# A change to a kernel

A Trainium2 kernel in raw Bass. Each change is traced through the code before it is run; then its result is given, and at the end why.

## The inputs

From the reference program:

~~~python
D_MODEL = 1024
BATCH = 1
SEQ = 256
DEPTH = 2
GRID_W = 64
CTX_LEN = 256
N_MIXERS = 4
Q_BLOCK = 128
CHUNK = 64
ROPE_THETA = 10000.0
NORM_EPS = 1e-6
N_MOD = 9
D_FF = 2816
DIFF_HEADS = 8
DIFF_HEAD_DIM = D_MODEL // DIFF_HEADS // 2
RET_HEADS = 4
RET_KEY_DIM = D_MODEL // RET_HEADS
RET_VAL_DIM = 2 * D_MODEL // RET_HEADS
HGRN_EXPAND = 128
HGRN_HEADS = D_MODEL // HGRN_EXPAND
HGRN_KEY_DIM = HGRN_EXPAND
HGRN_VAL_DIM = D_MODEL // HGRN_HEADS
GQA_HEAD_DIM = 128
GQA_Q_HEADS = D_MODEL // GQA_HEAD_DIM
GQA_KV_HEADS = 2
GQA_GROUP = GQA_Q_HEADS // GQA_KV_HEADS
kernel_name = "hybrid_interleaved_diffusion_trunk"
_drawn_inputs = setup_inputs
def setup_inputs(seed: int = 0) -> dict:
    key = jax.random.key(seed)
    ks = jax.random.split(key, 32)
    D, F = D_MODEL, D_FF
    cnt = [len(range(m, DEPTH, N_MIXERS)) for m in range(N_MIXERS)]
    nA, nB, nC, nD = cnt
    def nrm(i, shape, scale):
        return jax.random.normal(ks[i], shape, jnp.float32) * scale
    gqa_in = D + 2 * GQA_KV_HEADS * GQA_HEAD_DIM
    return {
        "x": nrm(0, (BATCH, SEQ, D), 1.0),
        "c": nrm(1, (BATCH, D), 1.0),
        "ctx": nrm(2, (BATCH, CTX_LEN, D), 1.0),
        "c_ctx": nrm(3, (D,), 1.0),
        "mod_w": nrm(4, (DEPTH, D, N_MOD * D), 0.5 * D ** -0.5),
        "mod_b": nrm(5, (DEPTH, N_MOD * D), 0.02),
        "ffn1_w13": nrm(6, (DEPTH, D, 2 * F), D ** -0.5),
        "ffn1_w2": nrm(7, (DEPTH, F, D), F ** -0.5),
        "ffn2_w13": nrm(8, (DEPTH, D, 2 * F), D ** -0.5),
        "ffn2_w2": nrm(9, (DEPTH, F, D), F ** -0.5),
        "diff_w_in": nrm(10, (nA, D, 3 * D), D ** -0.5),
        "diff_w_out": nrm(11, (nA, D, D), D ** -0.5),
        "diff_lambda": nrm(12, (nA, 4, DIFF_HEAD_DIM), 0.1),
        "diff_subln_g": 1.0 + nrm(13, (nA, 2 * DIFF_HEAD_DIM), 0.02),
        "ret_w_in": nrm(14, (nB, D, 6 * D), D ** -0.5),
        "ret_w_out": nrm(15, (nB, 2 * D, D), (2 * D) ** -0.5),
        "ret_decay_exp": 5.0 + jnp.arange(RET_HEADS, dtype=jnp.float32) + nrm(16, (nB, 2, RET_HEADS), 0.1),
        "hgrn_w_in": nrm(17, (nC, D, 5 * D), D ** -0.5),
        "hgrn_w_out": nrm(18, (nC, D, D), D ** -0.5),
        "hgrn_lb_logits": nrm(19, (DEPTH, D), 0.1),
        "hgrn_norm_g": 1.0 + nrm(20, (nC, HGRN_VAL_DIM), 0.02),
        "gqa_w_in": nrm(21, (nD, D, gqa_in), D ** -0.5),
        "gqa_w_out": nrm(22, (nD, D, D), D ** -0.5),
        "gqa_q_norm_g": 1.0 + nrm(23, (nD, GQA_HEAD_DIM), 0.02),
        "gqa_k_norm_g": 1.0 + nrm(24, (nD, GQA_HEAD_DIM), 0.02),
        "final_norm_g": 1.0 + nrm(25, (D,), 0.02),
    }
def setup_inputs(seed=0):
    import zlib
    import numpy as np
    out = dict(_drawn_inputs(seed))
    spreads = {}
    factors = {'diff_lambda': 3.766, 'diff_subln_g': 8.0, 'final_norm_g': 2.808}
    for name, (base, spread) in spreads.items():
        noise = np.random.default_rng([zlib.crc32(name.encode()), seed]).standard_normal(out[name].shape)
        drawn = base * np.exp(spread * noise) if base else spread * noise
        out[name] = __import__('jax').numpy.asarray(drawn.astype(out[name].dtype))
    for name, factor in factors.items():
        out[name] = (out[name] * factor).astype(out[name].dtype)
    return out
~~~

## The kernel

This version passes the check below. Parts that the changes do not touch are left out, as marked.

~~~python
from contextlib import ExitStack
import concourse.bass as bass
from concourse import mybir
import numpy as np
ALU = mybir.AluOpType
ACT = mybir.ActivationFunctionType
AX = mybir.AxisListType
F32 = mybir.dt.float32
F32R = mybir.dt.float32r
P = 128
D = 1024
DT = D // P
LAT = 256
CTX = 256
TOK = LAT + CTX
TT = TOK // P
F = 2816
FT = F // P
DEPTH = 2
# ... lines 20 to 23 left out
GRID_W = 64
THETA = 10000.0
CW = 256
W2_ROWS = (6, 5, 6, 5)
UP_PAIRS = F // CW
DH = 8
DD = 64
# ... lines 31 to 40 stand in the diff
UNITS = DEPTH * MODT // 2
START_UNITS = 2 * DT // 2
START_ROW_SHIFTS = ()
START_ROWS = [(part, d) for d in range(DT) for part in ("scale", "shift") if part == "scale" or d in START_ROW_SHIFTS]
START_MADE = [("shift", d) for d in range(DT) if d not in START_ROW_SHIFTS]
UNIT_STEPS = 4
PIECE = DT * CW // 2
UP_UNITS = 2 * UP_PAIRS - 1
G_STEPS = 18
def rope_rows(n_tokens, head_dim):
    nq = head_dim // 4
    t = np.arange(n_tokens, dtype=np.float32)
    row, col = np.floor(t / GRID_W).astype(np.float32), np.mod(t, GRID_W).astype(np.float32)
# ... lines 54 to 78 left out
def plan():
    phases = []
    at = dict(q=0, sa=0, sb=0, n=0, x=0, u=0, xh=0, nm=0, st=0, sq=0, fold=0, half=0, xp=0, unit=START_UNITS, fa=0)
    def add(kind, q=0, s=0, sa=0, sb=0, n=0, x=0, u=0, **kw):
# ... lines 83 to 96 left out
    for L in range(DEPTH):
        last = L == DEPTH - 1
# ... lines 99 to 119 left out
    for before, ph in zip(phases, phases[1:]):
# ... lines 121 to 126 left out
def row(t, i):
    if isinstance(i, int):
        return t[:, i, :]
    return t[:, bass.ds(i, 1), :].rearrange("p a b -> p (a b)")
def trunk(nc, tokens, columns, cond_rows, row_params, mod_start, mod_rows, f1_w13, f1_w2, f2_w13, f2_w2,
# ... lines 132 to 136 left out
    with ExitStack() as stack:
        def sb(name, shape, dt=F32, where=stack):
            return where.enter_context(nc.sbuf_tensor(name, shape, dt))
        def sem(name):
            return stack.enter_context(nc.semaphore(name))
        hT = sb("hT", [P, DT, TOK])
        xh = sb("xh", [P, DT, TOK], F32R)
        xl = sb("xl", [P, DT, TOK], F32R)
        raw = sb("raw", [P, 4, PIECE])
        cond_row = raw[:, 2:4, :]
        wh = sb("wh", [P, 2, 8, CW], F32R)
        wl = sb("wl", [P, 2, 8, CW], F32R)
        tmp = sb("tmp", [P, 5, TOK])
# ... lines 150 to 162 left out
        modw = sb("modw", [P, 2 * DT * P])
        modw_slot = modw[:].rearrange("p (s k) -> p s k", s=2)
        later, earlier, twice = (modw[:, n * 2 * LAT:(n + 1) * 2 * LAT].rearrange("p (k t) -> p k t", k=2)
                                 for n in range(3))
        ex_odd = modw[:].rearrange("p (b j t) -> p b j t", b=2, j=2)
        with ExitStack() as g:
            uh = sb("uh", [P, FT, TOK], F32R, where=g)
            ul = sb("ul", [P, FT, TOK], F32R, where=g)
        with ExitStack() as g:
# ... lines 172 to 177 stand in the diff
        extra_hi, extra_lo = (flat(uh[:, a:a + 4, :]).rearrange("p (k c) -> p k c", c=CW) for a in (4, 8))
        region = sb("region", [P, 2 * FT * TOK])
        taken = [0]
        def part(*shape, at=None):
            a = taken[0] if at is None else at
            n = int(np.prod(shape))
            taken[0] = a + n
            assert taken[0] <= 2 * FT * TOK
            names = "abcd"[:len(shape)]
            flat = region[:, a:a + n]
            if len(shape) == 1:
                return flat
            return flat.rearrange(f"p ({' '.join(names)}) -> p {' '.join(names)}",
                                  **{k: v for k, v in zip(names[1:], shape[1:])})
# ... lines 192 to 195 left out
        start_w = {tile: (part(DT, P) if tile in START_MADE else part(D))
                   for d in range(DT) for tile in (("shift", d), ("scale", d))}
        start_sq = [part(TOK) for _ in range(DT)]
        start_end = taken[0] - DT * TOK
# ... lines 200 to 202 left out
            return region[:, a:a + D], region[:, a + D:a + 2 * D]
        qk = part(2 * DH, TOK, at=0)
        vd = part(TT, D)
# ... lines 206 to 212 stand in the diff
        rroped = part(2, 2, LAT, at=taken[0] - TT * LAT)
        qr = part(DT, LAT)
        kr = part(DT, TOK)
        orawr = part(2 * D // P, LAT, at=taken[0] - DT * TOK)
        ylast = part(DT, LAT, at=0)
# ... lines 218 to 223 left out
        lam2, lam_e, neglam, subg = cols(2), cols(2), cols(1), cols(1)
# ... lines 225 to 230 left out
        pt = stack.enter_context(nc.psum_tensor("pt", [P, 8, TOK], F32))
        SUM, BC = 7, 6
        raw_landed = [sem(f"raw_landed{n}") for n in range(4)]
        hi_ready = sem("hi_ready")
        lo_ready = sem("lo_ready")
        chunk_done = sem("chunk_done")
        first_tile_done = [sem("first_tile_done0"), sem("first_tile_done1")]
        half_done, sq_folded = sem("half_done"), sem("sq_folded")
        evac = [sem("evac0"), sem("evac1")]
# ... lines 240 to 262 left out
        rope_landed, swapped, rope_terms, roped = (sem("rope_landed"), sem("swapped"), sem("rope_terms"),
                                                   sem("roped"))
# ... lines 265 to 268 left out
        pv_done, o_squared = sem("pv_done"), sem("o_squared")
        hvar_ready, hrstd_ready = sem("hvar_ready"), sem("hrstd_ready")
        o_scaled, o_turned, o_hi = sem("o_scaled"), sem("o_turned"), sem("o_hi")
# ... lines 272 to 328 left out
        def _(sp):
# ... lines 330 to 366 left out
            for ph in phases:
# ... lines 368 to 381 left out
                elif kind in ("diff_qk", "diff_v", "ret_q", "ret_k", "ret_mix", "ret_gate"):
                    w, col0, count = {"diff_qk": (diff_w_in, 0, 4), "diff_v": (diff_w_in, 2 * D, 2),
# ... lines 384 to 411 left out
        def _(pool):
# ... lines 413 to 421 left out
            def add(ph, e, T):
# ... lines 423 to 425 left out
                nc.gpsimd.tensor_tensor(ssq[:, 0:T], ssq[:, 0:T], tmp[:, e % 2, 0:T], ALU.add).then_inc(sq_added, 1)
            for ph in phases:
# ... lines 428 to 436 left out
                if ph.get("units"):
# ... lines 438 to 444 left out
                    if kind == "up" and ph["L"] == 0 and ph["f"] == 2:
                        pool.wait_ge(probs_turned, V)
                    if u0 == START_UNITS:
                        pool.wait_ge(lo_ready, 4)
                    for e in range(2):
                        fetch(u0, e, u0 // (MODT // 2))
                    for L in range(DEPTH):
                        a = max(u0 + 1, L * MODT // 2)
                        b = min(u0 + ph["units"], (L + 1) * MODT // 2)
                        if a < b:
                            with pool.Fori(a, b) as u:
# ... lines 456 to 465 stand in the diff
                if kind == "down":
                    clear(ph)
                    for e in range(POOLED):
                        add(ph, e, ph["T"])
                elif kind == "diff_attn":
                    for h in range(DH):
                        pool.wait_ge(hvar_ready, h + 1)
                        cut = slice(TT * h, TT * (h + 1))
                        nc.gpsimd.tensor_tensor(hrstd[:, cut], hvar[:, cut], nhalf.to_broadcast([P, TT]), ALU.pow).then_inc(hrstd_ready, 1)
# ... lines 475 to 485 left out
        def _(act):
# ... lines 487 to 489 left out
            def split(pair, s, rows=DT, late=False, pieces=(0, 1)):
                act.wait_ge(chunk_done, 2 * pair + s - 1)
                for p in pieces:
                    part_rows, k0 = halves_of(rows)[p], p * halves_of(rows)[0]
                    slot = raw_slot(late, s, p)
                    act.wait_ge(raw_landed[slot], 16 * raw_count(late, pair, s))
                    nc.scalar.copy(flat(wh[:, s, k0:k0 + part_rows]), raw[:, slot, 0:part_rows * CW]).then_inc(hi_ready, 1)
            def tile_done(set_use, s, t, n):
                if t == 0:
                    act.wait_ge(first_tile_done[s], set_use + 1)
                else:
                    act.wait_ge(chunk_done, n + 1)
            def square(d, cut):
                nc.scalar.activation(tmp[:, d % 2, cut], hT[:, d, cut], ACT.Square).then_inc(sq_ready, 1)
            def half_squares(ph, half):
                before = ph["before"]
                for t in range(2):
                    act.wait_ge(evac[half], 2 * (before[("sa", "sb")[half]] + 2 - half) + t + 1)
                    act.wait_ge(sq_added, (1 + POOLED) * (ph["n"] - 1) + POOLED + t)
                    square(POOLED + t, slice(half * LAT, (half + 1) * LAT))
            def copy_out(ph, dst, T, i, s, factor=1.0):
                for t in range(2):
                    tile_done((ph["sa"], ph["sb"])[s] + i, s, t, 2 * (ph["q"] + i) + s)
                    nc.scalar.activation(row(dst, 4 * i + 2 * s + t)[:, 0:T], pt[:, 2 * s + t, 0:T], ACT.Copy,
                                         scale=factor).then_inc(evac[s], 1)
                split(ph["q"] + i + 1, s, late=is_late(ph))
            def exps(u, b):
                nk = TOK if u % 2 == 0 else CTX
                act.wait_ge(shifted, 2 * u + b + 1)
                if u >= 2:
                    act.wait_ge(probs_turned, 2 * (u - 2) + b + 1)
                for j in range(2):
                    nc.scalar.activation(ex(u, b)[:, j, 0:nk], pt[:, 2 * b + j, 0:nk], ACT.Exp,
                                         bias=shift[:, 2 * b + j:2 * b + j + 1],
                                         accum_out=masses(u, b)[:, j:j + 1]).then_inc(exped, 1)
# ... lines 525 to 531 left out
            def decay_exps(h):
                act.wait_ge(dec_sum, h + 1)
                nc.scalar.activation(dec[:, h % 2, 0:2], dec[:, h % 2, 0:2], ACT.Exp).then_inc(dec_exp, 1)
                for k in range(2):
                    nc.scalar.activation(dec[:, h % 2, 2 + k], gap, ACT.Exp, scale=lgam[:, h:h + 1],
                                         bias=bias_f[:, 2 * h + k:2 * h + k + 1]).then_inc(dec_exp, 1)
                    nc.scalar.activation(tmp[:, 2 + h % 2, k * LAT:(k + 1) * LAT], gap, ACT.Exp,
                                         scale=nlgam[:, RH + h:RH + h + 1],
# ... lines 540 to 560 left out
            for n_ph, ph in enumerate(phases):
# ... lines 562 to 613 left out
                elif kind == "up":
# ... lines 615 to 618 left out
                    def pair(i):
# ... lines 620 to 632 left out
                        for t in range(2):
                            if T == LAT:
                                act.wait_ge(u_made, 2 * i + t + 1)
                            else:
                                act.wait_ge(evac[1], 2 * (s0[1] + i) + t + 1)
                            nc.scalar.copy(row(uh, 2 * i + t)[:, 0:T], tmp[:, 2 + t, 0:T]).then_inc(u_hi_done, 1)
# ... lines 639 to 642 left out
                elif kind == "down":
                    nc_, n = len(ph["rows"]), ph["n"]
                    for m in range(4 * nc_):
                        j, e = divmod(m, nc_)
                        if e == nc_ - 1 and not (ph["split"] and j == 3):
                            for t in range(2):
                                act.wait_ge(evac[j % 2], 2 * (s0[j % 2] + j // 2) + t + 1)
# ... lines 650 to 653 left out
                elif kind in ("diff_qk", "ret_q", "ret_k"):
                    dst, T = {"diff_qk": (qk, TOK), "ret_q": (qr, LAT), "ret_k": (kr, TOK)}[kind]
# ... lines 656 to 672 left out
                    if kind == "diff_qk":
                        with act.Fori(0, 2) as i:
                            for s in range(2):
                                copy_out(ph, dst, T, i, s, factor=DD ** -0.5)
                    with act.Fori(2, 4) as i:
# ... lines 678 to 698 stand in the diff
                        act.wait_ge(probs_turned, 2 * u + b + 1)
                        if u >= 2:
# ... lines 701 to 727 stand in the diff
                        nc.scalar.copy(yhl[:, 2 * b:2 * b + 2, 0:LAT],
                                       pt[:, b, :].rearrange("p (d t) -> p d t", d=2)).then_inc(y_hi, 1)
                    def square_r(h):
# ... lines 731 to 733 left out
                        nc.scalar.activation(tmp[:, 0:2, :].rearrange("p a c -> p (a c)"),
                                             orawr[:, 4 * h:4 * h + 4, :].rearrange("p a c -> p (a c)"),
                                             ACT.Square).then_inc(rsquared, 1)
                    act.wait_ge(roped, 2 * 2 * DH)
# ... lines 738 to 747 left out
                elif kind == "ret_gate":
                    def gate_pair(i):
                        for s in range(2):
                            for t in range(2):
                                tile_done(s0[s] + i, s, t, 2 * (q0 + i) + s)
                                nc.scalar.activation(tmp[:, t, 0:LAT], pt[:, 2 * s + t, 0:LAT], ACT.Silu).then_inc(evac[s], 1)
                            split(q0 + i + 1, s, late=late)
                            for t in range(2):
                                act.wait_ge(gated, 4 * i + 2 * s + t + 1)
                                nc.scalar.copy(row(oh, 4 * i + 2 * s + t), tmp[:, 2 + t, 0:LAT]).then_inc(gate_hi, 1)
# ... lines 758 to 762 left out
        def _(dve):
# ... lines 764 to 766 left out
            def rest(chunk, s, rows=DT, late=False, pieces=(0, 1)):
                for p in pieces:
                    part_rows, k0 = halves_of(rows)[p], p * halves_of(rows)[0]
                    cut = slice(k0, k0 + part_rows)
                    dve.wait_ge(hi_ready, 2 * chunk + p + 1)
                    nc.vector.tensor_tensor(flat(wl[:, s, cut]), raw[:, raw_slot(late, s, p), 0:part_rows * CW],
                                            flat(wh[:, s, cut].bitcast(F32)), ALU.subtract).then_inc(lo_ready, 1)
# ... lines 774 to 781 left out
            def tile_done(set_use, s, t, n):
                if t == 0:
                    dve.wait_ge(first_tile_done[s], set_use + 1)
                else:
                    dve.wait_ge(chunk_done, n + 1)
# ... lines 787 to 815 left out
                        dve.wait_ge(first_tile_done[half], before[("sa", "sb")[half]] + 3 - half)
# ... lines 817 to 926 left out
            for n_ph, ph in enumerate(phases):
# ... lines 928 to 1083 left out
                elif kind == "down":
                    nc_ = len(ph["rows"])
                    dve.wait_ge(gate_ready, ph["n"])
                    for m in range(4 * nc_):
                        j, e = divmod(m, nc_)
                        g = j % 2
                        if e == nc_ - 1 and not (ph["split"] and j == 3):
                            for t in range(2):
# ... lines 1092 to 1103 left out
                                ins.then_inc(evac[g], 1)
# ... lines 1105 to 1119 left out
                elif kind == "ret_k":
                    before = ph["before"]
                    dve.wait_ge(rope_landed, 32)
                    for h in range(RH):
                        dve.wait_ge(evac[h % 2], 2 * ((before["sa"], before["sb"])[h % 2] + h // 2 + 1))
# ... lines 1125 to 1128 left out
                    for i in range(2):
                        for s in range(2):
                            h = 2 * i + s
                            rest(2 * (q0 + i + 1) + s, s, late=late)
# ... lines 1133 to 1135 left out
                            dve.wait_ge(evac[s], 2 * (s0[s] + i + 1))
                            rope_pair(RH + h, h % 2, kr[:, 2 * h:2 * h + 2, 0:LAT])
                            if h == 2:
# ... lines 1139 to 1166 stand in the diff
                        dve.wait_ge(scored, 2 * u + b + 1)
                        nc.vector.tensor_reduce(shift[:, 2 * b:2 * b + 2], pt[:, 2 * b:2 * b + 2, 0:nk], AX.X, ALU.max,
                                                negate=True).then_inc(shifted, 1)
                    def ratios(u):
# ... lines 1171 to 1176 left out
                        nc.vector.scalar_tensor_tensor(ratio[:, 0:2], m[:, 0:4:2], neglam, ratio[:, 2:4], ALU.mult,
                                                       ALU.mult).then_inc(ratio_ready, 1)
                        dve.wait_ge(ratio_ready, 2 * u + 2)
                    def mix(u, b):
                        nk = TOK if u % 2 == 0 else CTX
                        e = ex(u, b)
                        nc.vector.scalar_tensor_tensor(e[:, 0, 0:nk], e[:, 1, 0:nk], ratio[:, b:b + 1],
                                                       e[:, 0, 0:nk], ALU.mult, ALU.add).then_inc(mixed, 1)
                    def square_masses(h):
                        if h >= 2:
                            dve.wait_ge(hvar_ready, h - 1)
                        m0 = mass[:, 8 * (h % 2):8 * (h % 2) + 8:2]
# ... lines 1189 to 1194 stand in the diff
                        dve.wait_ge(mass_squared, h + 1)
                        nc.vector.scalar_tensor_tensor(hvar[:, TT * h:TT * (h + 1)], o_sums[:, TT * (h % 2):TT * (h % 2 + 1)], 1.0 / P,
                                                       mass_eps[:, TT * (h % 2):TT * (h % 2 + 1)], ALU.mult,
                                                       ALU.add).then_inc(hvar_ready, 1)
                    def scale_o(h):
                        dve.wait_ge(hrstd_ready, h + 1)
                        if h >= 2:
# ... lines 1202 to 1212 stand in the diff
                            if v % 2:
                                ratios(v // 2)
                                mix(v // 2, 0)
                            if v % 4 == 3:
# ... lines 1217 to 1224 stand in the diff
                        if v + 2 < V:
                            row_max(v // 2 + 1, v % 2)
                elif kind == "ret_mix":
# ... lines 1228 to 1231 left out
                    def sum_halves(h, s):
                        tiles = orawr[:, 4 * h + 2 * s:4 * h + 2 * s + 2, :]
                        halves = pt[:, 4 + 2 * s:6 + 2 * s, :].rearrange("p b (j t) -> p b j t", j=2)
                        dve.wait_ge(chunk_done, 2 * (q0 + h) + s + 1)
# ... lines 1236 to 1238 left out
                    def fold_r(h):
                        dve.wait_ge(rsquared, h + 1)
                        nc.vector.tensor_tensor(tmp[:, 0, :], tmp[:, 0, :], tmp[:, 1, :], ALU.add).then_inc(rfolded, 1)
                        if h < RH - 1:
                            dve.wait_ge(rfolded, 2 * h + 1)
                            nc.vector.tensor_tensor(qr[:, 2 * h, :], tmp[:, 0, 0:LAT], tmp[:, 0, LAT:], ALU.add).then_inc(rfolded, 1)
# ... lines 1245 to 1262 left out
                    mean(hvar[:, 0:2 * RH], pt[:, SUM, 0:2 * RH], RV).then_inc(rvar, 1)
# ... lines 1264 to 1289 left out
        def _(pe):
# ... lines 1291 to 1297 left out
            def products(chunk, s, out_set, use, nk, hi, lo, T, start, stop, between=None, by_row=None, weights=None):
                w_hi, w_lo = weights or (wh[:, s], wl[:, s])
                def one(t, k, parts):
                    a, b = start and k == 0, stop and k == nk - 1
                    cut = slice(t * P, (t + 1) * P)
                    bank = pt[:, 2 * out_set + t, 0:T]
# ... lines 1304 to 1338 left out
                else:
                    for k in range(nk):
                        a = one(0, k, ("hi", "lo"))
                    if stop:
                        a.then_inc(first_tile_done[out_set], 1)
# ... lines 1344 to 1347 left out
                b.then_inc(chunk_done, 1)
            def claim(s, set_use, t):
                if not (isinstance(set_use, int) and set_use == 0):
                    pe.wait_ge(evac[s], 2 * set_use - 1 + t)
            def piece(chunk, k):
                for p, row0 in enumerate((0, halves_of(DT)[0])):
                    if k == row0:
                        pe.wait_ge(lo_ready, 2 * chunk + p + 1)
# ... lines 1356 to 1362 left out
            def start_products(d):
                halves = TOK // LAT
                for s in range(2):
                    pe.wait_ge(lo_ready, 2 * (d // (DT // 2)) + s + 1)
                    if s == 0:
                        pe.wait_ge(x_hi_done, halves * (d + 1))
                    for t in range(2):
                        cut, bank = slice(t * P, (t + 1) * P), pt[:, 2 * s + t, :]
                        nc.tensor.matmul(bank, wh[:, s, d, cut], xh[:, d, :], start=(d == 0), stop=False)
                        nc.tensor.matmul(bank, wl[:, s, d, cut], xh[:, d, :], start=False, stop=False)
                pe.wait_ge(x_ready, d + 1)
                for s in range(2):
                    for t in range(2):
                        cut, bank = slice(t * P, (t + 1) * P), pt[:, 2 * s + t, :]
                        ins = nc.tensor.matmul(bank, wh[:, s, d, cut], xl[:, d, :], start=False, stop=(d == DT - 1))
                        if d == DT - 1:
                            ins.then_inc((first_tile_done[s], chunk_done)[t], 1)
# ... lines 1380 to 1385 stand in the diff
                    half = slice(j * DD, (j + 1) * DD)
                    ins = nc.tensor.matmul(pt[:, 2 * b + j, 0:nk],
# ... lines 1388 to 1393 stand in the diff
                if h:
                    pe.wait_ge(x_ready, head_x + h)
                for b in range(TT):
                    cut = slice(b * P, (b + 1) * P)
                    ins = nc.tensor.transpose(pt[:, SUM, cut], tmp[:, 2 + h % 2, cut], ident)
                ins.then_inc(o_turned, 1)
            def x_tiles(T):
                return (lambda k: xh[:, k, 0:T]), (lambda k: xl[:, k, 0:T])
# ... lines 1402 to 1429 left out
            def score_r(h):
                b0 = 0 if h else 4
                pe.wait_ge(roped, 2 * DH + 2 * RH + 2 * (h + 1))
# ... lines 1433 to 1468 left out
            def linear_pair(ph, i, T, beside=(), extra=False):
                hi, lo = x_tiles(T)
                if ph["kind"] == "up" and T == LAT:
                    hi, lo = (lambda k: xh[:, k, :]), None
# ... lines 1473 to 1564 left out
            for ph in phases:
                kind, q0, s0, T = ph["kind"], ph["q"], (ph["sa"], ph["sb"]), ph.get("T")
# ... lines 1567 to 1576 left out
                elif kind in ("diff_qk", "ret_q", "ret_gate"):
                    count, T = {"diff_qk": (4, TOK), "ret_q": (2, LAT), "ret_gate": (4, LAT)}[kind]
# ... lines 1579 to 1583 left out
                        linear_pair(ph, 0, T, [lambda: [sum_r(h) for h in range(RH)], spread_r])
                    with pe.Fori(1, count) as i:
                        linear_pair(ph, i, T)
# ... lines 1587 to 1613 stand in the diff
                        pe.wait_ge(mixed, 2 * u + b + 1)
                        if u or b:
                            pe.wait_ge(probs_ready, 2 * u + b)
# ... lines 1617 to 1644 stand in the diff
                    hi, lo = x_tiles(TOK)
                    pe.wait_ge(x_even, ph["xp"])
                    pe.wait_ge(x_odd, ph["xp"])
                    for i in range(2):
                        for s in range(2):
                            products(2 * (q0 + i) + s, s, s, s0[s] + i, DT, hi, lo, TOK, True, True)
# ... lines 1651 to 1664 left out
                elif kind == "down":
                    nc_, x0, u0 = len(ph["rows"]), ph["x"], ph["u"]
                    if ph["f"] and T == LAT:
                        hi, lo = (lambda k: uh[:, k, :]), None
# ... lines 1669 to 1675 stand in the diff
                    for m in range((3 if ph["split"] else 4) * nc_):
                        j, e = divmod(m, nc_)
                        k0, rows_, g = first_row(ph, e), ph["rows"][e], j % 2
                        by_row = None
                        h_, l_ = (lambda k, k0=k0: hi(k0 + k)), (lo and (lambda k, k0=k0: lo(k0 + k)))
# ... lines 1681 to 1691 left out
                    if ph["split"]:
# ... lines 1693 to 1697 left out
                        for i, (m, e, half) in enumerate(passes):
                            cut = slice(half * LAT, (half + 1) * LAT)
                            first, final = half not in halves[:i], half not in halves[i + 1:]
                            fresh = all(m != before for before, _, _ in passes[:i])
                            spent = all(m != after for after, _, _ in passes[i + 1:])
                            for t in range(2):
                                if first:
                                    claim(half, s0[half] + 2 - half, t)
                                bank = pt[:, 2 * half + t, 0:LAT]
# ... lines 1707 to 1730 left out
def laid_out(inputs):
    a = {name: np.asarray(v) for name, v in inputs.items()}
    both = np.concatenate([a["x"][0], a["ctx"][0]])
    cond = np.stack([a["c"][0], a["c_ctx"]])
    ret_cols = np.concatenate([np.arange(2 * D).reshape(-1, RK)[:, rope_order()].reshape(-1), np.arange(2 * D, a["ret_w_in"].shape[2])])
    first = a["mod_w"][0][:, 0:D].reshape(DT, P, DT, P)
# ... lines 1737 to 1763 left out
~~~

## The check

Each version is built for the chip and then run in the instruction-level simulator with its race detector on. The run must end, and the outputs must be finite and agree with the reference within bounds. A version can fail by a data race, a semaphore race, a deadlock, NaN or inf, wrong values, a read of memory that it has not written, or a refusal by the build. The simulator fills memory that was never written with NaN and refuses most reads of bytes that still belong to an earlier tile.

## Change 1, to the kernel above

~~~diff
--- before.py
+++ after.py
@@ -31,10 +31,18 @@
 LAM_INIT = 0.8 - 0.6 * float(np.exp(np.float64(0.0)))
 V = 4 * DH
 TURN_LAG = 4
-AT_SQUARE, AT_HI = TURN_LAG + 5, TURN_LAG + 10
-AT_MEAN, AT_SCALE, AT_LO = TURN_LAG + 6, TURN_LAG + 7, TURN_LAG + 10
-AT_TURN = TURN_LAG + 10
+AT_VALUES = (TURN_LAG + 3, TURN_LAG + 4)
+AT_SQUARE, AT_HI = TURN_LAG + 5, TURN_LAG + 9
+AT_MEAN, AT_SCALE, AT_LO = TURN_LAG + 5, TURN_LAG + 6, TURN_LAG + 9
+AT_TURN = TURN_LAG + 9
 V_STEPS = 4 * (DH - 1) + AT_HI + 1
+FILL = 2 * DT
+FILL_STEPS = ((1, (4, 4, 4, 4)), (6, (2,) * 8), (15, (3, 2, 2, 2, 2, 2, 3)), (23, (3, 2, 2, 2, 2, 2, 3)))
+AT_FILLED = {5: 0, 14: 1, 22: 2, 30: 3}
+AT_SPLIT, AT_REST = {4: (-1, 1), 15: (0, 0), 32: (0, 1)}, {4: (-1, 1), 16: (0, 0), 33: (0, 1)}
+ROPE_ORDER = [r for h in range(DH) for r in (h, DH + h)]
+ROPES_FIRST = 8
+AT_ROPE = {6 + 2 * n: ROPES_FIRST + 2 + n for n in range(6)}
 RH = 4
 RK = 256
 RV = 512
@@ -172,6 +180,8 @@
             ohl = sb("ohl", [P, 2 * D // P, TOK], F32R, where=g)
             oh, ol = ohl[:, :, 0:LAT], ohl[:, :, LAT:TOK]
         with ExitStack() as g:
+            head_out = sb("head_out", [P, 2 * DH, TOK], F32R, where=g)
+        with ExitStack() as g:
             xn = sb("xn", [P, 2, TT, D], F32R, where=g)
             aTr = sb("aTr", [P, 2, TT, LAT], F32R, where=g)
             yhl = sb("yhl", [P, DT, TOK], F32R, where=g)
@@ -206,7 +216,7 @@
         ex_even = part(2, 2, TOK)
         aTd = part(2, TT, LAT)
         droped = part(2, LAT)
-        other_rows = part(2 * DH, LAT, at=taken[0] - 2 * LAT - 2 * TT * LAT - 4 * TOK)
+        other_rows = part(2 * DH, LAT)
         xs_at = 2 * TT * D + 2 * TT * LAT
         xs = part(DT, TOK, at=xs_at)
         dec = part(2, TT, LAT)
@@ -456,10 +466,10 @@
                                 for e in range(2):
                                     fetch(u, e, L)
                 if kind == "diff_v":
-                    for s in range(2):
-                        pool.wait_ge(evac[s], 2 * (ph["sa"], ph["sb"])[s])
                     n = DD // 4
                     for g in range(4):
+                        for s in range(2):
+                            pool.wait_ge(evac[s], 2 * ((ph["sa"], ph["sb"])[s] - 3 + g))
                         for b in range(P // n):
                             pool.dma_start(other_rows[b * n:(b + 1) * n, 4 * g:4 * g + 4, :],
                                            qk[(b ^ 1) * n:((b ^ 1) + 1) * n, 4 * g:4 * g + 4, 0:LAT]).then_inc(swap_landed[g], 16)
@@ -678,21 +688,17 @@
                         for s in range(2):
                             copy_out(ph, dst, T, i, s)
                 elif kind == "diff_v":
-                    dst, count = vd, 2
                     act.wait_ge(lam_step, 2)
                     nc.scalar.activation(lam_e, lam2, ACT.Exp).then_inc(lam_exp, 1)
-                    def values_out(i, last=False):
-                        for s in range(2):
-                            for b in range(2):
-                                tile_done(s0[s] + i, s, b, 2 * (q0 + i) + s)
-                                nc.scalar.copy(dst[:, 2 * b:2 * b + 2, bass.ds((2 * i + s) * CW, CW)],
-                                               pt[:, 2 * s + b, :].rearrange("p (a c) -> p a c", a=2)).then_inc(evac[s], 1)
-                                if last and s == 1 and b == 0:
-                                    exps(0, 0)
-                            if not (last and s == 1):
-                                split(q0 + i + 1, s, late=late)
-                    for i in range(count):
-                        values_out(i, last=(i == count - 1))
+                    for s in range(2):
+                        for b in range(2):
+                            tile_done(s0[s], s, b, 2 * q0 + s)
+                            nc.scalar.copy(vd[:, 2 * b:2 * b + 2, s * CW:(s + 1) * CW],
+                                           pt[:, 2 * s + b, :].rearrange("p (a c) -> p a c", a=2)).then_inc(evac[s], 1)
+                            if s == 1 and b == 0:
+                                exps(0, 0)
+                        if s == 0:
+                            split(q0 + 1, 0, late=late)
                 elif kind == "diff_attn":
                     def turn_out(u, b):
                         k0, nt = (0, TT) if u % 2 == 0 else (TT // 2, TT // 2)
@@ -701,27 +707,37 @@
                             act.wait_ge(pv_done, u - 1)
                         nc.scalar.copy(aTd[:, u % 2, k0:k0 + nt, b * P:(b + 1) * P],
                                        pt[:, 4, k0 * P:(k0 + nt) * P].rearrange("p (k c) -> p k c", k=nt)).then_inc(probs_ready, 1)
+                    values = ph["before"]
+                    def filled(f):
+                        s, b = divmod(f, 2)
+                        tile_done((values["sa"], values["sb"])[s] + 1, s, b, 2 * (values["q"] + 1) + s)
+                        nc.scalar.copy(vd[:, 2 * b:2 * b + 2, (2 + s) * CW:(3 + s) * CW],
+                                       pt[:, 6, :].rearrange("p (a c) -> p a c", a=2)).then_inc(evac[s], 1)
                     def square_o(h):
                         act.wait_ge(pv_done, 2 * h + 2)
                         if h >= 2:
                             act.wait_ge(hvar_ready, h - 1)
                         for b in range(TT):
                             at = TT * (h % 2) + b
-                            nc.scalar.activation(tmp[:, 0, b * P:(b + 1) * P], pt[:, 5 + h % 2, b * P:(b + 1) * P], ACT.Square,
+                            nc.scalar.activation(tmp[:, 0, b * P:(b + 1) * P], pt[:, 5, b * P:(b + 1) * P], ACT.Square,
                                                  accum_out=o_sums[:, at:at + 1]).then_inc(o_squared, 1)
                     def hi_o(h):
                         act.wait_ge(o_turned, h + 1)
-                        nc.scalar.activation(xh[:, h, :], pt[:, SUM, :], ACT.Copy, scale=subg).then_inc(o_hi, 1)
+                        nc.scalar.activation(head_out[:, h, :], pt[:, SUM, :], ACT.Copy, scale=subg).then_inc(o_hi, 1)
                     for v in range(V_STEPS):
+                        if AT_SQUARE <= v < AT_SQUARE + 4 * DH and (v - AT_SQUARE) % 4 == 0:
+                            square_o((v - AT_SQUARE) // 4)
                         if TURN_LAG <= v < V + TURN_LAG:
                             turn_out((v - TURN_LAG) // 2, (v - TURN_LAG) % 2)
                         if 0 < v < V:
                             exps(v // 2, v % 2)
-                        if v == 4:
-                            split(q0, 1, late=late)
-                        for at, step in ((AT_SQUARE, square_o), (AT_HI, hi_o)):
-                            if at <= v < at + 4 * DH and (v - at) % 4 == 0:
-                                step((v - at) // 4)
+                        if v in AT_FILLED:
+                            filled(AT_FILLED[v])
+                        if v in AT_SPLIT:
+                            pair, s = AT_SPLIT[v]
+                            split(q0 + pair, s, late=late)
+                        if AT_HI <= v < AT_HI + 4 * DH and (v - AT_HI) % 4 == 0:
+                            hi_o((v - AT_HI) // 4)
                 elif kind == "ret_mix":
                     def rows_hi(h, b):
                         act.wait_ge(y_made, 4 * h + b + 1)
@@ -1139,28 +1155,27 @@
                                 probs(0)
                     decays(1)
                 elif kind == "diff_v":
-                    count = 2
                     dve.wait_ge(lam_exp, 1)
                     nc.vector.tensor_tensor(neglam, lam_e[:, 1:2], lam_e[:, 0:1], ALU.subtract).then_inc(lam_step, 1)
                     dve.wait_ge(lam_step, 3)
                     nc.vector.tensor_scalar(neglam, neglam, -LAM_INIT, None, ALU.add).then_inc(lam_step, 1)
                     nc.vector.tensor_scalar(subg, gcols[:, DT:DT + 1], 1.0 - LAM_INIT, None, ALU.mult).then_inc(lam_step, 1)
                     dve.wait_ge(lam_step, 5)
-                    def rope(r, bank, tile):
+                    def rope(n):
+                        r = ROPE_ORDER[n]
+                        tile, other = qk[:, r, 0:LAT], tmp[:, (1, 4)[n % 2], 0:LAT]
                         dve.wait_ge(swap_landed[r // 4], 16 * P * 4 // DD)
-                        nc.vector.tensor_tensor(tmp[:, bank % 2, 0:LAT], other_rows[:, r, :], droped[:, 1], ALU.mult).then_inc(rope_terms, 1)
+                        nc.vector.tensor_tensor(other, other_rows[:, r, :], droped[:, 1], ALU.mult).then_inc(rope_terms, 1)
                         nc.vector.tensor_tensor(tile, tile, droped[:, 0], ALU.mult).then_inc(rope_terms, 1)
-                        dve.wait_ge(rope_terms, 2 * r + 2)
-                        nc.vector.tensor_tensor(tile, tile, tmp[:, bank % 2, 0:LAT], ALU.add).then_inc(roped, 1)
+                        dve.wait_ge(rope_terms, 2 * n + 2)
+                        nc.vector.tensor_tensor(tile, tile, other, ALU.add).then_inc(roped, 1)
                     dve.wait_ge(rope_landed, 16)
                     for s in range(2):
                         dve.wait_ge(evac[s], 2 * s0[s])
-                    for i in range(count):
-                        for s in range(2):
-                            for e in range(4):
-                                rope(8 * i + 4 * s + e, 4 + e, row(qk, 8 * i + 4 * s + e)[:, 0:LAT])
-                            if not (i == count - 1 and s == 1):
-                                rest(2 * (q0 + i + 1) + s, s, late=late)
+                    for n in range(ROPES_FIRST):
+                        if n == ROPES_FIRST - 2:
+                            rest(2 * (q0 + 1), 0, late=late)
+                        rope(n)
                 elif kind == "diff_attn":
                     def row_max(u, b):
                         nk = TOK if u % 2 == 0 else CTX
@@ -1189,6 +1204,8 @@
                         nc.vector.scalar_tensor_tensor(mass_eps[:, TT * (h % 2):TT * (h % 2 + 1)], m0, EPS, m0, ALU.mult,
                                                        ALU.mult).then_inc(mass_squared, 1)
                     row_max(0, 0)
+                    rope(ROPES_FIRST)
+                    rope(ROPES_FIRST + 1)
                     row_max(0, 1)
                     def mean_o(h):
                         dve.wait_ge(o_squared, TT * (h + 1))
@@ -1202,11 +1219,11 @@
                             dve.wait_ge(o_turned, h - 1)
                         factors = hrstd[:, TT * h:TT * (h + 1)].rearrange("p (b o) -> p b o", o=1).broadcast_to([P, TT, P])
                         nc.vector.tensor_tensor(tmp[:, 2 + h % 2, :].rearrange("p (b d) -> p b d", b=TT),
-                                                pt[:, 5 + h % 2, :].rearrange("p (b d) -> p b d", b=TT), factors,
+                                                pt[:, 5, :].rearrange("p (b d) -> p b d", b=TT), factors,
                                                 ALU.mult).then_inc(o_scaled, 1)
                     def lo_o(h):
                         dve.wait_ge(o_hi, h + 1)
-                        nc.vector.scalar_tensor_tensor(xl[:, h, :], pt[:, SUM, :], subg, xh[:, h, :].bitcast(F32),
+                        nc.vector.scalar_tensor_tensor(head_out[:, DH + h, :], pt[:, SUM, :], subg, head_out[:, h, :].bitcast(F32),
                                                        ALU.mult, ALU.subtract).then_inc(x_ready, 1)
                     for v in range(V_STEPS):
                         if v < V:
@@ -1217,8 +1234,11 @@
                                 square_masses(v // 4)
                         if v % 2 == 0 and 0 < v <= V:
                             mix(v // 2 - 1, 1)
-                        if v == 4:
-                            rest(2 * q0 + 1, 1)
+                        if v in AT_REST:
+                            pair, s = AT_REST[v]
+                            rest(2 * (q0 + pair) + s, s, late=late)
+                        if v in AT_ROPE:
+                            rope(AT_ROPE[v])
                         for at, step in ((AT_MEAN, mean_o), (AT_SCALE, scale_o), (AT_LO, lo_o)):
                             if at <= v < at + 4 * DH and (v - at) % 4 == 0:
                                 step((v - at) // 4)
@@ -1380,6 +1400,8 @@
             def score(u, b):
                 h, g = u // 2, u % 2
                 nk, k0 = (TOK, 0) if g == 0 else (CTX, LAT)
+                if g == 0 and b == 0:
+                    pe.wait_ge(roped, 2 * (h + 1))
                 if u:
                     pe.wait_ge(exped, 4 * (u - 1) + 2 * b + 2)
                 for j in range(2):
@@ -1388,6 +1410,11 @@
                                            qk[half, h, g * LAT + b * P:g * LAT + (b + 1) * P],
                                            qk[half, DH + h, k0:k0 + nk], start=True, stop=True)
                 ins.then_inc(scored, 1)
+            def value_products(at, s, n, k):
+                cut = slice(n * P, (n + 1) * P)
+                nc.tensor.matmul(at, xh[:, k, cut], wh[:, s, k, :], start=(k == 0), stop=False)
+                nc.tensor.matmul(at, xh[:, k, cut], wl[:, s, k, :], start=False, stop=False)
+                return nc.tensor.matmul(at, xl[:, k, cut], wh[:, s, k, :], start=False, stop=(k == DT - 1))
             head_x = next(ph["x"] for ph in phases if ph["kind"] == "diff_attn")
             def turn_head(h):
                 pe.wait_ge(o_scaled, h + 1)
@@ -1587,27 +1614,19 @@
                     if kind == "diff_qk":
                         pe.wait_ge(unit_step, UNIT_STEPS * (ph["unit"] + ph["units"] - START_UNITS))
                 elif kind == "diff_v":
-                    count = 2
-                    def natural_pair(i, last=False):
-                        for s in range(2):
-                            pe.wait_ge(lo_ready, 2 * (2 * (q0 + i) + s + 1))
-                            claim(s, s0[s] + i, 1)
-                            for n in range(TT):
-                                at = pt[:, 2 * s + n // 2, (n % 2) * CW:(n % 2 + 1) * CW]
-                                cut = slice(n * P, (n + 1) * P)
-                                for k in range(DT):
-                                    nc.tensor.matmul(at, xh[:, k, cut], wh[:, s, k, :], start=(k == 0), stop=False)
-                                    nc.tensor.matmul(at, xh[:, k, cut], wl[:, s, k, :], start=False, stop=False)
-                                    ins = nc.tensor.matmul(at, xl[:, k, cut], wh[:, s, k, :], start=False, stop=(k == DT - 1))
-                                if n == 1:
-                                    ins.then_inc(first_tile_done[s], 1)
-                                if n == 1 and s == 1 and last:
-                                    pe.wait_ge(evac[0], 2 * (s0[0] + count))
-                                    pe.wait_ge(roped, DH + 1)
-                                    score(0, 0)
-                            ins.then_inc(chunk_done, 1)
-                    natural_pair(0)
-                    natural_pair(1, last=True)
+                    for s in range(2):
+                        pe.wait_ge(lo_ready, 2 * (2 * q0 + s + 1))
+                        claim(s, s0[s], 1)
+                        for n in range(TT):
+                            at = pt[:, 2 * s + n // 2, (n % 2) * CW:(n % 2 + 1) * CW]
+                            for k in range(DT):
+                                ins = value_products(at, s, n, k)
+                            if n == 1:
+                                ins.then_inc(first_tile_done[s], 1)
+                            if n == 1 and s == 1:
+                                pe.wait_ge(evac[0], 2 * (s0[0] + 1))
+                                score(0, 0)
+                        ins.then_inc(chunk_done, 1)
                 elif kind == "diff_attn":
                     def turn_probs(u, b):
                         k0 = 0 if u % 2 == 0 else TT // 2
@@ -1617,28 +1636,49 @@
                         for k in range(k0, TT):
                             ins = turn(pt[:, 4, k * P:(k + 1) * P], ex(u, b)[:, 0, (k - k0) * P:(k - k0 + 1) * P])
                         ins.then_inc(probs_turned, 1)
+                    before = ph["before"]
+                    def fill(f, a, b):
+                        s, half = divmod(f, 2)
+                        if a == 0:
+                            if half == 0:
+                                pe.wait_ge(lo_ready, 2 * (2 * (before["q"] + 1) + s + 1))
+                            if f:
+                                was, t = divmod(f - 1, 2)
+                                pe.wait_ge(evac[was], 2 * ((before["sa"], before["sb"])[was] + 1) + t + 1)
+                        for i in range(a, b):
+                            n, k = 2 * half + i // DT, i % DT
+                            ins = value_products(pt[:, 6, (n % 2) * CW:(n % 2 + 1) * CW], s, n, k)
+                        if b == FILL:
+                            ins.then_inc((first_tile_done[s], chunk_done)[half], 1)
+                    def fills(v):
+                        for f, (first, counts) in enumerate(FILL_STEPS):
+                            if first <= v < first + len(counts):
+                                a = sum(counts[:v - first])
+                                fill(f, a, a + counts[v - first])
                     def values(u):
                         h, g = u // 2, u % 2
                         k0 = 0 if g == 0 else TT // 2
                         pe.wait_ge(probs_ready, 2 * u + 2)
-                        if g == 0 and h >= 2:
-                            pe.wait_ge(o_scaled, h - 1)
+                        if g == 0 and h:
+                            pe.wait_ge(o_scaled, h)
+                        if g == 0 and h in (4, 6):
+                            pe.wait_ge(evac[h // 2 - 2], 2 * ((before["sa"], before["sb"])[h // 2 - 2] + 2))
                         for b in range(LAT // P):
                             at = g * LAT + b * P
                             for k in range(k0, TT):
-                                ins = nc.tensor.matmul(pt[:, 5 + h % 2, at:at + P], aTd[:, u % 2, k, b * P:(b + 1) * P],
+                                ins = nc.tensor.matmul(pt[:, 5, at:at + P], aTd[:, u % 2, k, b * P:(b + 1) * P],
                                                        vd[:, k, h * P:(h + 1) * P], start=(k == k0), stop=(k == TT - 1))
                         ins.then_inc(pv_done, 1)
-                    for s in range(2):
-                        pe.wait_ge(evac[s], 2 * s0[s])
-                    pe.wait_ge(roped, 16)
+                    pe.wait_ge(evac[1], 2 * (before["sb"] + 1))
                     for v in range(V_STEPS):
                         if 0 < v < V:
                             score(v // 2, v % 2)
+                        fills(v)
                         if TURN_LAG <= v < V + TURN_LAG:
                             turn_probs((v - TURN_LAG) // 2, (v - TURN_LAG) % 2)
-                        if TURN_LAG + 2 <= v < V + TURN_LAG + 2 and (v - TURN_LAG) % 2 == 0:
-                            values((v - TURN_LAG) // 2 - 1)
+                        for g in range(2):
+                            if AT_VALUES[g] <= v < AT_VALUES[g] + 4 * DH and (v - AT_VALUES[g]) % 4 == 0:
+                                values(2 * ((v - AT_VALUES[g]) // 4) + g)
                         if AT_TURN <= v < AT_TURN + 4 * (DH - 2) and (v - AT_TURN) % 4 == 0:
                             turn_head((v - AT_TURN) // 4)
                 elif kind == "ret_k":
@@ -1669,7 +1709,7 @@
                     elif ph["f"]:
                         hi, lo = (lambda k: uh[:, k, 0:T]), (lambda k: ul[:, k, 0:T])
                     elif ph["L"] == 0:
-                        hi, lo = x_tiles(T)
+                        hi, lo = (lambda k: head_out[:, k, 0:T]), (lambda k: head_out[:, DH + k, 0:T])
                     else:
                         hi, lo = (lambda k: ohl[:, k, :]), None
                     ready, upto = (u_ready, u0 - FT) if ph["f"] else (x_ready, x0 - sum(ph["rows"]))
~~~

### Trace

1. Hunks in order.
- Constants: `AT_VALUES` = (7, 8), `AT_SQUARE` = `AT_MEAN` = 9, `AT_SCALE` = 10, `AT_HI` = `AT_LO` = `AT_TURN` = 13, `V_STEPS` = 42; fill, split and rope tables.
- New `head_out` [P, 16, 512] F32R in its own scope, sharing space with `uh` and with `qk` in `region`.
- `other_rows` stops aliasing `ex_even`/`aTd`.
- Pool: `evac` waits per swap group g.
- ACT `diff_v`: one pair only. ACT `diff_attn`: `filled` reads bank 6, `square_o` bank 5, `hi_o` writes `head_out`, three splits.
- DVE: ropes reordered, eight moved into `diff_attn`, scratch `tmp[:, 1]`/`tmp[:, 4]`; `scale_o` bank 5; `lo_o` writes `head_out`; three rests.
- PE: `score` waits on `roped`; second value pair through bank 6; `values` through bank 5; `down` of layer 0 reads `head_out`.

2. Space. `qk` 8192, `vd` 4096, `ex_even` 2048, `aTd` 2048, `droped` 512, `other_rows` 4096 words sum to 20992, under 2·22·512 = 22528. `head_out` has 16 rows against 44 of `uh` plus `ul`, so no growth.

3. Pool wait. With S the set count at `diff_v`, `copy_out` pair i of `diff_qk` ends at `evac[s]` = 2(S−4+i+1) and writes rows 4i..4i+3. Group g waits 2(S−3+g): exactly pair g. The old rope was in place after the swap; `rope` still waits `swap_landed[r // 4]` before altering `qk[:, r]`. The swap of group g reads only rows of group g, so that is closed. The earlier tenants of the new `other_rows` bytes (`start_sq`, then `ul`) are last used in the start phase and in the first `down`, upstream of `diff_qk`.

4. Rope counts. `ROPE_ORDER` = 0, 8, 1, 9, …; `score` for head h waits `roped` ≥ 2(h+1), covering rows h and 8+h. Head h scores first at v = 4h. Ropes 0..9 precede the loop (heads 0..4). Ropes 10..15 run at DVE steps 6..16; head 5 needs 12 at v = 20, head 7 needs 16 at v = 28. Total stays 16. Scratch `tmp[:, 1]` is rewritten by rope n+2 after rope n's add read it, with a wait on `rope_terms` for rope n+1 between; that wait names rope n+1's products, issued after rope n's add. The old code alternated two slots likewise, and the DVE queue is strict FIFO. `square_o` writes `tmp[:, 0]`, `scale_o` slots 2 and 3: disjoint.

5. Fill counts. Let Q = `before["q"]`, so q0 = Q+2. The counts sum to 16 for each f (4·4, 2·8, 3+10+3). Fills end at steps 4, 13, 21, 29; `filled` runs at 5, 14, 22, 30; the next fills start at 6, 15, 23. Fill f waits `evac[was]` = 2(S+1)+t+1, the increment of `filled(f−1)`. `chunk_done` after `diff_v` is 2Q+2; f=1 makes 2Q+3 = n+1 for n = 2(Q+1); f=3 makes 2Q+4. Both agree. Within bank 6 the group at columns 0:256 finishes before the group at 256:512 starts; by the Trainium skill, "PSUM — Partial Sum Buffer", the second start clears bits and leaves data. `values` for h = 4 waits `evac[0]` = 2(S+2), columns 512:768; h = 6 waits for set 1, at step 31 after `filled(3)` at 30.

6. Weights. `lo_ready` for chunk 2(Q+1) comes from `rest` before rope 6, after `split(q0 + 1, 0)`; its wait `chunk_done` ≥ 2Q+1 is met by set 0. Split (−1, 1) at v = 4 is pair Q+1, wait 2Q+2, used by fill 2 at 15. Split (0, 0) at v = 15 waits `chunk_done` ≥ 2Q+3, after fill 1 released `wh[:, 0]`. Split (0, 1) at 32 waits 2Q+4. Chunks arrive in order 2Q+2 … 2Q+5, so `hi_ready` and `lo_ready` count as before. `rest` overwrites `wl` only behind `hi_ready`. The DMA side and `raw_count` are left out.

7. Bank 5, now single. PE: `values(2h)` at 7+4h, `values(2h+1)` at 8+4h. `square_o(h)` waits `pv_done` 2h+2; `mean_o` waits `o_squared`; pool waits `hvar_ready`; `scale_o` waits `hrstd_ready`; `values(2h+2)` at 11+4h waits `o_scaled` ≥ h+1. ACT read, DVE read and next PE write are chained. The odd `values` follows the even one on PE.

8. `aTd` and cycles. `turn_out(u, b)` at step 4+2u+b waits `pv_done` ≥ u−1, that is `values(u−2)`. For u = 2: ACT step 8, `values(0)` at PE step 7, which needs `probs_ready` 2 from ACT step 5. For u = 3: ACT step 10, `values(1)` at PE step 8, needing `probs_ready` 4 from ACT step 7. PE step 8 runs `score(4, 0)` and the fill, then `turn_probs(2, 0)`, then `values(1)`; ACT step 9 starts with `square_o(0)`, which waits for `values(1)`. PE step 9 `score(4, 1)` waits `exped` 16, from `exps(3, 1)` at ACT step 7. `values(2)` at step 11 needs `scale_o(0)` at DVE step 10; DVE step 9 ends with `row_max(5, 1)`, which waits for `score(5, 1)` at PE step 11. That score is first in step 11, ahead of `values(2)`; it waits `exped` of (4, 1), ACT step 9, and `turn_probs(3, 0)` at step 10 waits `mixed` from DVE step 7. `turn_probs(3, 1)` at step 11 waits `mix(3, 1)` at step 8 and `probs_ready` 7 from ACT step 10. No cycle. The pattern repeats with period 4.

9. Later DVE steps. `lo_o(0)` at step 13 waits `hi_o(0)`, behind `turn_head(0)` at PE step 13; DVE step 12 ended with `row_max(7, 0)`, needing PE step 14, which follows step 13. PE step 13 needs `mix(4, 1)` (step 10) and `o_scaled` 1: available. PE step 14 `score(7, 0)` needs `exps(6, 0)` at ACT step 12, behind `row_max(6, 0)` at DVE step 10. `rest` at DVE step 16 needs ACT step 15; `exps(7, 1)` needs DVE step 13. ACT step 14 `filled(1)` needs PE step 13. All point backwards. Bank 7: `turn_head(1)` waits `x_ready` from `lo_o(0)`. Heads 6 and 7 are turned in lines left out.

10. Bank 6 before fill 0. Fill 0 has no claim on the bank (`if f:` skips it). The printed `pe.wait_ge(unit_step, ...)` at the end of `diff_qk` precedes it. `BC` = 6 users are left out; the old kernel first wrote bank 6 for head 1, later than step 1. After the phase, ACT's last read is `filled(3)`, which PE awaits at h = 6.

11. `head_out`. Rows h and 8+h are written by ACT and DVE as F32R, and `down` reads them behind `x_ready`, incremented by `lo_o`, which waited `o_hi`. Its bytes were `uh` rows, last read by PE in the first `down`, before `diff_qk`, and then `qk`, row for row: PE reads `qk` rows h and 8+h last in head h's scores (steps 4h to 4h+3), ahead of `turn_head(h)`, which `hi_o(h)` waits for. `extra_hi`/`extra_lo` are rows 4..11 of `uh`, overlapping `head_out` rows 4..11; their users are left out, so the overlap cannot be followed. The fills read `xh`/`xl`, which `hi_o` and `lo_o` no longer write.

12. Removed waits. PE's `evac[0]` wait is replaced by 2(S+1) before `score(0, 0)` into banks 0/1; `evac[1]` 2(S+1) guards `score(0, 1)` into banks 2/3. With `ex_even` no longer under `other_rows`, `exps(0, 0)` needs no rope order.

13. Weighing. Every printed count matches and no wait cycle appears. The riskiest new access is the PE write of bank 5 for the next head, closed by `pe.wait_ge(o_scaled, h)`. Open but unseen: the `extra_hi` overlap with `head_out` and the earlier user of bank 6; either would show as a data race. The forecast is a pass.

Verdict before the run: it passes the check (chance of passing: 72 in 100).

### Result

The version passed the check. It also gave the right result on a Trainium2 chip.

## Why change 1 passed

A near version failed with a data race:

~~~text
PsumBankConflict: PSUM bank conflict (core 0): Activation READ(pt) and the earlier PE WRITE(pt) both use PSUM bank 5, partitions 0-31, and nothing orders them: the earlier instruction is PE instruction #2584 and engine Activation is only synchronized with PE instructions through #2580.
Prior Instruction I-7720 :  PE Matmult out=[dt.float32@pt_set+2944:[[4096, 128], [1, 128]]] in=[dt.float32@region_set+11264:[[22528, 128], [1, 128]], dt.float32@region_set+16256:[[22528, 128], [1, 128]]] start_tensor_calc=False stop_tensor_calc=True tile_size=(128, 128) tile_position=(0, 0)  update:S[pv_done]++1
[cut]
~~~

From that version to this one:

~~~diff
--- before.py
+++ after.py
@@ -33,5 +33,5 @@
 TURN_LAG = 4
 AT_VALUES = (TURN_LAG + 3, TURN_LAG + 4)
-AT_SQUARES, AT_HI = (TURN_LAG + 4, TURN_LAG + 5), TURN_LAG + 9
+AT_SQUARE, AT_HI = TURN_LAG + 5, TURN_LAG + 9
 AT_MEAN, AT_SCALE, AT_LO = TURN_LAG + 5, TURN_LAG + 6, TURN_LAG + 9
 AT_TURN = TURN_LAG + 9
@@ -714,9 +714,9 @@
                         nc.scalar.copy(vd[:, 2 * b:2 * b + 2, (2 + s) * CW:(3 + s) * CW],
                                        pt[:, 6, :].rearrange("p (a c) -> p a c", a=2)).then_inc(evac[s], 1)
-                    def squares_o(h, g):
-                        act.wait_ge(pv_done, 2 * h + g + 1)
-                        if h >= 2 and g == 0:
+                    def square_o(h):
+                        act.wait_ge(pv_done, 2 * h + 2)
+                        if h >= 2:
                             act.wait_ge(hvar_ready, h - 1)
-                        for b in range(2 * g, 2 * g + 2):
+                        for b in range(TT):
                             at = TT * (h % 2) + b
                             nc.scalar.activation(tmp[:, 0, b * P:(b + 1) * P], pt[:, 5, b * P:(b + 1) * P], ACT.Square,
@@ -726,6 +726,6 @@
                         nc.scalar.activation(head_out[:, h, :], pt[:, SUM, :], ACT.Copy, scale=subg).then_inc(o_hi, 1)
                     for v in range(V_STEPS):
-                        if AT_SQUARES[1] <= v < AT_SQUARES[1] + 4 * DH and (v - AT_SQUARES[1]) % 4 == 0:
-                            squares_o((v - AT_SQUARES[1]) // 4, 1)
+                        if AT_SQUARE <= v < AT_SQUARE + 4 * DH and (v - AT_SQUARE) % 4 == 0:
+                            square_o((v - AT_SQUARE) // 4)
                         if TURN_LAG <= v < V + TURN_LAG:
                             turn_out((v - TURN_LAG) // 2, (v - TURN_LAG) % 2)
@@ -737,6 +737,4 @@
                             pair, s = AT_SPLIT[v]
                             split(q0 + pair, s, late=late)
-                        if AT_SQUARES[0] <= v < AT_SQUARES[0] + 4 * DH and (v - AT_SQUARES[0]) % 4 == 0:
-                            squares_o((v - AT_SQUARES[0]) // 4, 0)
                         if AT_HI <= v < AT_HI + 4 * DH and (v - AT_HI) % 4 == 0:
                             hi_o((v - AT_HI) // 4)
~~~

The two halves of a head's output already shared a bank; the change puts all heads into bank 5: `pt[:, 5 + h % 2, ...]` becomes `pt[:, 5, ...]`. PE writes columns 0:256 in `values(2h)` at step 7+4h and columns 256:512 in `values(2h+1)` at step 8+4h. PE waits for no ACT read of bank 5 between the two, so none may fall there. `act.wait_ge(pv_done, 2 * h + 2)` in `square_o` holds all four squares until both have completed, and `pe.wait_ge(o_scaled, h)` holds the next head's write until the readers are done.

The near version had `act.wait_ge(pv_done, 2 * h + g + 1)`. For g = 0 this is 2h+1, so ACT read columns 0:256 with nothing ordering it against `values(2h+1)`. The message names that writer. I-7720 increments `pv_done` and writes `pt_set+2944` = 5·512+384, the last block of the odd half. Its inputs are `region_set+11264` = 8192+3·1024 for `vd` (k = 3, head 0), and `region_set+16256` = 14336+1024+768+128 for `aTd` slot 1. This makes it `values(1)`. The four instructions #2581 to #2584 match its four matmuls in number. The reader is `squares_o(0, 0)`: it is the one printed ACT read of bank 5 in this phase that waits for `pv_done` 1 only.

The rule comes from the message and from the Trainium skill, "PSUM — Partial Sum Buffer": two engines on one bank and quadrant collide even at disjoint columns, so a bank is guarded whole.

The trace in hindsight. Step 7 decided it. It listed "`square_o(h)` waits `pv_done` 2h+2" and chained the ACT read, the DVE read and the next PE write on bank 5. It did not state that disjoint columns still collide. Step 13 named `o_scaled` as the riskiest guard, while the near run points at the `pv_done` wait. Steps 6, 9, 10 and 11 rested on left-out lines: the weight DMAs, the turns of heads 6 and 7, the earlier users of bank 6, and the `extra_hi` overlap with `head_out`. Step 4 closed the scratch reuse on the `rope_terms` wait of the rope in between, on queue order and on the old code. The race detector raised none of these doubts.

To carry over. When a change puts several matmul groups into one PSUM bank, check that each ScalarE or VectorE reader waits for the last PE write to that bank that could overlap it, not only for the columns it reads. Check also that the next PE write waits for the last reader.
